# A change to a kernel

A Trainium2 kernel in raw Bass. Each change is traced through the code before it is run; then its result is given, and at the end why.

## The inputs

From the reference program:

~~~python
D_MODEL = 1024
BATCH = 1
SEQ = 1024
DEPTH = 2
DEC_BATCH = 8
DEC_SEQ = 8
PAST_LEN = 4096
PAGE_SIZE = 128
F32 = jnp.float32
EPS = 1e-6
N_EVEN = (DEPTH + 1) // 2
N_ODD = DEPTH // 2
GLA_HEADS = 4
GLA_DK = 64
GLA_DV = 128
GLA_RANK = 16
GLA_TAU = 16.0
GLA_CHUNK = 64
GLA_QK = GLA_HEADS * GLA_DK
GLA_VW = GLA_HEADS * GLA_DV
MLA_HEADS = 8
MLA_NOPE = 64
MLA_ROPE = 32
MLA_V = 64
MLA_QK = MLA_NOPE + MLA_ROPE
MLA_VW = MLA_HEADS * MLA_V
Q_LORA = 384
KV_LORA = 256
ROPE_THETA = 10000.0
Q_BLOCK = 128
EVEN_SPLITS = (GLA_QK, GLA_QK, GLA_VW, GLA_VW, GLA_RANK, Q_LORA, KV_LORA, MLA_ROPE, MLA_VW)
EVEN_IN = sum(EVEN_SPLITS)
EVEN_MIX = GLA_VW + MLA_VW
D_RNN = 1280
RNN_BLOCKS = 10
RNN_BW = D_RNN // RNN_BLOCKS
CONV_W = 4
LRU_C = 8.0
kernel_name = 'hybrid_gla_mla_rglru_step'
~~~

The reference program's inputs, by name, type and shape:

~~~text
x_prompt: float32 [1, 1024, 1024]
x_sample: float32 [8, 8, 1024]
state_gla: float32 [1, 8, 4, 64, 128]
cache_ckv: float32 [1, 320, 128, 256]
cache_kr: float32 [1, 320, 128, 32]
state_rglru_h: float32 [1, 8, 1280]
state_rglru_conv: float32 [1, 8, 3, 1280]
page_table: int32 [8, 32]
ln_even: float32 [1, 1024]
w_in_even: float32 [1, 1024, 2736]
gla_w_f2: float32 [1, 16, 256]
gla_b_f: float32 [1, 256]
gla_out_norm: float32 [1, 128]
mla_q_norm: float32 [1, 384]
mla_kv_norm: float32 [1, 256]
mla_w_uq: float32 [1, 384, 768]
mla_w_ukv: float32 [1, 256, 1024]
mla_qh_norm: float32 [1, 96]
mla_kh_norm: float32 [1, 96]
w_out_even: float32 [1, 1024, 1024]
ln_odd: float32 [1, 1024]
w_in_odd: float32 [1, 1024, 2560]
conv_w: float32 [1, 4, 1280]
conv_b: float32 [1, 1280]
rg_w_a: float32 [1, 10, 128, 128]
rg_b_a: float32 [1, 1280]
rg_w_x: float32 [1, 10, 128, 128]
rg_b_x: float32 [1, 1280]
rg_lambda: float32 [1, 1280]
w_out_odd: float32 [1, 1280, 1024]
~~~

## The kernel

This version passes the check below. Parts that the changes do not touch are left out, as marked.

~~~python
from contextlib import ExitStack
import itertools
import numpy as np
import concourse.bass as bass
from concourse import mybir
F32 = mybir.dt.float32
F32R = mybir.dt.float32r
I32 = mybir.dt.int32
ALU = mybir.AluOpType
ACT = mybir.ActivationFunctionType
X = mybir.AxisListType.X
EPS = 1e-6
P = 128
DM = 1024
KC = DM // P
SEQ = 1024
NB, NT = 8, 8
NS = NB * NT
TOK = SEQ + NS
PT = SEQ // P
TILES = PT + 1
HG, DK, DV, RANK = 4, 64, 128, 16
TAU = 16.0
CH = 64
NCH = SEQ // CH
HM, NOPE, ROPE, VD = 8, 64, 32, 64
QKD = NOPE + ROPE
QL, KVL = 384, 256
QW = HG * DK
# ... lines 30 to 36 left out
PAST, PAGE = 4096, 128
# ... lines 38 to 47 left out
HALVES = (slice(0, 64), slice(64, P))
def rows(t):
    return P if t < PT else NS
def cols(t):
    return slice(t * P, t * P + rows(t))
def over(ap, axis, n):
    a = ap.unsqueeze(axis)
    shape = list(a.shape)
    shape[axis] = n
    return a.broadcast_to(shape)
class Steps:
    def __init__(self, sem):
        self.sem, self.n = sem, 0
# ... lines 61 to 64 left out
class Core:
    def __init__(self, nc, ctx):
        self.nc, self.ctx, self.kept = nc, ctx, {}
# ... lines 68 to 70 left out
        self.pool_steps = Steps(self.sem("pool_steps"))
    def inverse_root(self, pool, x):
        return pool.tensor_tensor(x, x, self.mhalf[0:x.shape[0], :].broadcast_to(list(x.shape)), ALU.pow)
    def sem(self, name):
        handle = self.nc.alloc_semaphore(name=name, num=self.spare.pop(0) if self.spare else None)
        self.own.append(handle)
        return handle
# ... lines 78 to 95 left out
    def sb(self, ctx, name, shape, dt=F32, side="left"):
        return ctx.enter_context(self.nc.sbuf_tensor(name, shape, dt, side=side))
    def ps(self, ctx, name, shape):
        return ctx.enter_context(self.nc.psum_tensor(name, shape, F32))
# ... lines 100 to 103 left out
    def table(ctx, name, shape, rows_of=False):
# ... lines 105 to 127 left out
        step = c.dve_steps
# ... lines 129 to 139 left out
def norm_transpose(c, layer, src, gain, xh, xl, load_constants=None, wait_constants=None, prepare=None):
# ... lines 141 to 143 left out
    with ExitStack() as ctx:
# ... lines 145 to 148 left out
        sq = c.sb(ctx, tag + "sq", [P, DM])
# ... lines 150 to 159 left out
        with nc.Block() as block:
# ... lines 161 to 170 left out
            def _(act):
# ... lines 172 to 176 left out
                def high(t):
                    n = first + t
                    act.wait_ge(gained, n + 1)
                    split_high(act, xh[:, :, cols(t)], whole[:, n % 2, :, 0:rows(t)]).then_inc(high_made, 1)
# ... lines 181 to 195 left out
            def _(dve):
# ... lines 197 to 203 left out
                for t in range(TILES):
# ... lines 205 to 208 left out
                    dve.tensor_tensor(whole[:, n % 2, :, 0:rows(t)], pt[(first + t) % 2][:, :, 0:rows(t)],
                                      over(gain[:, :], 2, rows(t)), ALU.mult).then_inc(gained, 1)
# ... lines 211 to 233 left out
def project_even(c, d, xh, xl, gla_in, qm, km, et):
    first_sem = len(c.own)
    nc = c.nc
    v, qk, fa = gla_in
    RAW, PARTS = 2, 10
    blocks = [(C_Q, 512), (C_V, VW), (C_GA, VW), (C_CQ, QL), (C_CK, KVROW), (C_GB, VW)]
    with ExitStack() as ctx:
# ... lines 241 to 267 left out
        before = {u: n for n, (u, _, _) in enumerate(spilled)}
# ... lines 269 to 275 left out
        with nc.Block() as block:
# ... lines 277 to 287 left out
            def _(dve):
# ... lines 289 to 301 left out
                def floor(i):
                    dve.wait_ge(made, units.index(("f", i)) + 1)
                    dve.tensor_scalar(g[:, :], flat(i), c.b_f[:, i:i + 1], 0.0, ALU.add, ALU.min).then_inc(floored, 1)
# ... lines 305 to 307 left out
                    dve.sem_inc(summed, 1)
# ... lines 309 to 311 left out
                    dve.tensor_tensor(qm[:, i, :], qk[:, i, :], qm[:, i, :], ALU.mult).then_inc(scaled, 1)
                    dve.wait_ge(exped, 4 * i + 2)
                    dve.tensor_tensor(km[:, i, :], qk[:, 2 + i, :], km[:, i, :], ALU.mult).then_inc(scaled, 1)
                    dve.wait_ge(exped, 4 * i + 3)
                    dve.wait_ge(scaled, 4 * i + 2)
                    dve.tensor_tensor(qk[:, i, :], qk[:, i, :], e[:, :], ALU.mult).then_inc(scaled, 1)
# ... lines 318 to 320 left out
                    dve.tensor_tensor(qk[:, 2 + i, :], qk[:, 2 + i, :], end[:, :], ALU.mult).then_inc(scaled, 1)
# ... lines 322 to 329 left out
            def _(pe):
                for u, (b, i) in enumerate(units):
# ... lines 332 to 352 left out
                    else:
                        n = blocks[b][1]
                        for k in range(KC):
# ... lines 356 to 358 left out
                            for part, (x, w) in enumerate(((xh, wh), (xh, wl), (xl, wh))):
                                mm = pe.matmul(z[0:rows(i), 0, 0:n], x[:, k, cols(i)], w[:, m % PARTS, 0:n],
# ... lines 361 to 364 left out
                    if b in last_of and i == last_of[b]:
                        pe.wait_ge(made, u + 1)
                        pe.sem_inc(w_used, 1)
            @block.scalar
            def _(act):
# ... lines 370 to 396 left out
                act.activation(fh[:, KC * RANK:], c.ones[:, :], ACT.Copy, scale=0.0)
# ... lines 398 to 401 left out
                for u, (b, i) in enumerate(units):
# ... lines 403 to 410 left out
                    elif b in (0, "fa"):
                        m = P if b == 0 else RANK
                        dst = qk[:, i, :] if b == 0 else fa[:, :]
                        scale = DK ** -0.5 if b == 0 and i < 2 else 1.0
                        act.activation(dst[:, 0:2 * third].rearrange("p (a n) -> p a n", a=2), z[0:m, 0:2, 0:third],
                                       ACT.Copy, scale=scale)
                        act.activation(dst[:, 2 * third:], z[0:m, 2, 0:TOK - 2 * third], ACT.Copy, scale=scale)\
                           .then_inc(kept, 1)
                    else:
# ... lines 420 to 427 left out
                        done = act.activation(dst, z[0:r, 0, 0:blocks[b][1]], ACT.Silu if b in (2, 5) else ACT.Copy)
                        done.then_inc(kept, 1)
                        if b >= 2:
                            act.wait_ge(kept, u + 1)
                            name, lo, hi = places[b]
                            act.dma_start(d[name][cols(i), lo:hi], dst).then_inc(stored[n % 2], 16)
# ... lines 434 to 441 left out
def gla(c, d, big, ga, v, qk, qm, km, et, cqk, lat):
    first_sem = len(c.own)
    nc = c.nc
    with ExitStack() as ctx:
        csq = c.sb(ctx, "csq", [P, QL])
        cm = c.sb(ctx, "gla_causal", [P, P])
        cms = c.sb(ctx, "gla_causal_s", [NS, NS])
# ... lines 449 to 479 stand in the diff
                for dst, name in ((cm, "gla_causal"), (cms, "gla_causal_s"), (rm, "gla_rows")):
                    sp.dma_start(dst[:, :], d[name]).then_inc(masks_in, 16)
                for t in range(TILES):
# ... lines 483 to 511 stand in the diff
                    mm.then_inc(k_made, 1)
                def updates(t):
                    pe.wait_ge(k_kept, t + 1)
# ... lines 515 to 521 stand in the diff
                            mm = pe.matmul(pu[n % 2][w, h // 2, :], k_tok[s, t % 2, h * DK:(h + 1) * DK],
                                           v[s, t, h * DV:(h + 1) * DV], start=True, stop=True)
# ... lines 524 to 554 stand in the diff
                    if t + 1 < PT:
# ... lines 556 to 577 stand in the diff
                                       v[0:NS, PT, h * DV:(h + 1) * DV], start=True, stop=True)
                    mm.then_inc(u_made, 1)
# ... lines 580 to 590 stand in the diff
                    pool.tensor_tensor(g4, g4, over(c.out_norm[0:rows(t), :], 1, HG), ALU.mult).then_inc(ga_scaled, 1)
                gates(0)
                gates(1)
                for t in range(TILES):
                    if t + 2 < TILES:
                        gates(t + 2)
                    r = r4[0:rows(t), t, :]
                    pool.wait_ge(o_summed, t + 1)
                    c.pool_steps(pool, pool.tensor_scalar(r, r, EPS, None, ALU.add))
                    c.inverse_root(pool, r).then_inc(o_rooted, 1)
                pool.wait_ge(latents_squared, 1)
                c.pool_steps(pool, pool.tensor_scalar(lat[:, 0:PT, 0:2], lat[:, 0:PT, 0:2], EPS, None, ALU.add))
                c.pool_steps(pool, pool.tensor_scalar(lat[0:NS, PT:, 0:2], lat[0:NS, PT:, 0:2], EPS, None, ALU.add))
                for m in (lat[:, 0:PT, 0:2], lat[0:NS, PT:, 0:2]):
                    c.pool_steps(pool, pool.tensor_tensor(m, m, over(c.mhalf[0:m.shape[0], :], 1, m.shape[1])
                                                          .broadcast_to(list(m.shape)), ALU.pow))
            @block.scalar
            def _(act):
                for t in range(TILES):
                    r = rows(t)
                    act.wait_ge(tile_in[t // 3], 96)
                    for i, (a, b) in enumerate(((0, QL), (QL, QL + KVL), (QL + KVL, QL + KVROW))):
                        n = (QL, KVL, QKD)[i]
                        c.act_steps(act, act.activation(csq[0:r, 0:b - a], cqk[0:r, t, a:b], ACT.Square,
# ... lines 615 to 638 stand in the diff
                    step(dve, dve.scalar_tensor_tensor(out=a_sb[0:r, t % 2, 0:HG:2, 0:r], in0=pa[0][0:r, :, 0:r],
                                                       scalar=3e38, in1=over(mask[0:r, :], 1, 2),
                                                       op0=ALU.min, op1=ALU.mult))
# ... lines 642 to 667 stand in the diff
                    dve.tensor_reduce(r4[0:r, t, :], sq[0:r, :].rearrange("p (h n) -> p h n", h=HG), X, ALU.add)\
                       .then_inc(o_summed, 1)
                def finish(t):
                    r = rows(t)
                    dve.wait_ge(o_rooted, t + 1)
# ... lines 673 to 683 stand in the diff
                    keep(t + 1)
                    if t >= 1:
# ... lines 686 to 692 stand in the diff
                        last.then_inc(z_made, 1)
# ... lines 694 to 700 stand in the diff
                last.then_inc(zk_made, 1)
                finish(PT - 1)
                sums(PT)
                dve.wait_ge(o_made, TILES)
                for b in range(NB):
                    state(NCH + b)
                finish(PT)
    c.retire(first_sem)
def rotate(dve, step, out, x, a, b, rot, each=False):
    n, h = x.shape[1], ROPE // 2
    def r(lo, hi):
        return rot[:, :, lo:hi] if each else over(rot[:, lo:hi], 1, n)
# ... lines 713 to 715 left out
    return dve.tensor_tensor(out, a, b, ALU.add)
def mla_heads(c, d, cqk, lat, QT, QS, KT, VB):
    first_sem = len(c.own)
    nc = c.nc
    with ExitStack() as ctx:
# ... lines 721 to 731 left out
        pt = c.ps(ctx, "mla_pt", [P, HM, P])
        pq = c.ps(ctx, "mla_pq", [P, 2, 512])
        pkv = c.ps(ctx, "mla_pkv", [P, 2, 512])
        ph = c.ps(ctx, "mla_ph", [P, HM, P])
# ... lines 736 to 741 left out
        state_out = c.shared("gla_state_out")
        h_summed, h_rooted = c.sem("h_summed"), c.sem("h_rooted")
        def kv4(n):
            return pkv[0:n, :, :].rearrange("p a (h w) -> p a h w", w=NOPE + VD)
        def four(ap):
            return ap.rearrange("p (a h) w -> p a h w", a=2)
# ... lines 748 to 754 stand in the diff
                    sp.wait_ge(cn_made, t + 1)
                    dst = d["ckv_p"][cols(t), :] if t < PT else d["ckv_s"]
                    sp.dma_start(dst, cqk[0:rows(t), t, QL:QL + KVL]).then_inc(ckv_out, 16)
                sp.wait_ge(ckv_out, 16 * TILES)
# ... lines 759 to 810 left out
            @block.gpsimd
            def _(pool):
                for t in range(TILES):
                    pool.wait_ge(h_summed, t + 1)
# ... lines 815 to 821 stand in the diff
                        act.wait_ge(qkv_made, t - 1)
                    act.activation(cT[:, t % 2, :, 0:rows(t)], pt[:, 0:5, 0:rows(t)], ACT.Copy).then_inc(ct_kept, 1)
                def heads(t):
                    act.wait_ge(q_turned, t + 1)
                    act.activation(QT[:, :, cols(t)] if t < PT else QS[:, :, :], ph[0:QKD, :, 0:rows(t)], ACT.Copy)\
                       .then_inc(QT_kept, 1)
                    if t < PT:
                        act.wait_ge(k_turned, t + 1)
                        act.activation(KT[:, :, cols(t)], pt[0:QKD, :, 0:rows(t)], ACT.Copy).then_inc(KT_kept, 1)
                latents(0)
                for t in range(TILES):
# ... lines 833 to 840 left out
                    act.activation(four(q[0:r, t % 2]), pq4, ACT.Copy)
                    act.activation(four(sqq[0:r, :, :]), pq4, ACT.Square, scale=QKD ** -0.5).then_inc(q_kept, 1)
                    if t + 1 < TILES:
                        latents(t + 1)
                    if t < PT:
                        act.activation(VB[0:r, t, :].rearrange("p (a h w) -> p a h w", a=2, w=VD),
                                       kv4(r)[:, :, :, NOPE:], ACT.Copy)
                    act.activation(four(sqk[0:r, :, :]), kv4(r)[:, :, :, 0:NOPE], ACT.Square, scale=QKD ** -0.5)
                    act.activation(four(k[0:r, t % 2, :, 0:NOPE]), kv4(r)[:, :, :, 0:NOPE], ACT.Copy).then_inc(kv_kept, 1)
# ... lines 850 to 853 left out
            def _(dve):
                step = c.dve_steps
                def latents(t):
                    r = rows(t)
                    dve.scalar_tensor_tensor(out=cqk[0:r, t, 0:QL], in0=cqk[0:r, t, 0:QL], scalar=lat[0:r, t, 0:1],
                                             in1=c.q_norm[0:r, :], op0=ALU.mult, op1=ALU.mult)
                    ckv = cqk[0:r, t, QL:QL + KVL]
                    dve.scalar_tensor_tensor(out=ckv, in0=ckv, scalar=lat[0:r, t, 1:2],
# ... lines 862 to 868 stand in the diff
                    step(dve, dve.tensor_tensor(g, cqk[0:r, tt, QL + KVL:], over(c.kh_norm[0:r, NOPE:], 1, n), ALU.mult))
                    step(dve, rotate(dve, step, g, g, ta[0:r, 0:n, :], tb[0:r, 0:n, :], c.rot[0:r, tt, :], True))
                for t in range(TILES):
                    r = rows(t)
# ... lines 873 to 877 left out
                    step(dve, dve.tensor_reduce(rq, sqq[0:r, :, :], X, ALU.add))
                    step(dve, dve.tensor_scalar(rq, rq, EPS, None, ALU.add))
                    dve.wait_ge(kv_kept, t + 1)
                    step(dve, dve.tensor_reduce(rk, sqk[0:r, :, :], X, ALU.add))
                    dve.tensor_scalar(rk, rk, lat[0:r, t, 2:3], EPS, ALU.add, ALU.add).then_inc(h_summed, 1)
                    step(dve, dve.tensor_tensor(qt, qt, over(c.gq[0:r, :], 1, HM), ALU.mult))
                    dve.wait_ge(h_rooted, t + 1)
                    step(dve, dve.tensor_tensor(qt, qt, over(rq, 2, QKD), ALU.mult))
                    step(dve, rotate(dve, step, qt[:, :, NOPE:], qt[:, :, NOPE:], ta[0:r, :, :], tb[0:r, :, :],
                                     c.rot[0:r, t, :]))
                    if t < PT:
                        dve.tensor_tensor(kt[:, :, 0:NOPE], kt[:, :, 0:NOPE], over(rk, 2, NOPE), ALU.mult)
                        step(dve, dve.tensor_tensor(kt[:, :, NOPE:], over(krr[0:r, t, :], 1, HM), over(rk, 2, ROPE),
# ... lines 891 to 897 left out
                    dve.sem_inc(heads_made, 1)
    c.retire(first_sem)
def prompt_attention(c, d, big, QT, KT, VB, gb, wk, nmask):
# ... lines 901 to 906 left out
    last_of = {i: n for n, (i, h) in enumerate(units)}
# ... lines 908 to 920 left out
    with ExitStack() as ctx:
# ... lines 922 to 927 left out
        s = [c.ps(ctx, f"att_s{i}", [P, 2 * 512]) for i in range(2)]
        pt = [c.ps(ctx, f"att_pt{i}", [P, 4, P]) for i in range(2)]
        po = [c.ps(ctx, f"att_po{i}", [P, 512]) for i in range(2)]
# ... lines 931 to 942 left out
        with nc.Block() as block:
# ... lines 944 to 950 left out
            def _(pe):
                def score(n):
# ... lines 953 to 955 left out
                    for e in range(HEADS[i]):
                        for a in range(0, (i + 1) * P, 512):
                            w = min(512, (i + 1) * P - a)
                            mm = pe.matmul(heads(n)[:, e, a:a + w], QT[:, h + e, cols(i)], KT[:, h + e, a:a + w],
# ... lines 960 to 1006 left out
            def _(act):
                def keep_out(i):
                    act.wait_ge(o_turned, PT - i)
                    act.activation(big[:, 4:8, cols(i)], pt[outs[i] % 2][:, :, :], ACT.Copy).then_inc(o_kept, 1)
# ... lines 1011 to 1071 left out
def page_queries(c, d, QS, wk, nmask, WQ, qhl, QR, M, ACC, table, rotp, cp, kr, pages_in):
    first_sem = len(c.own)
    nc = c.nc
    with ExitStack() as ctx:
# ... lines 1076 to 1093 left out
        with nc.Block() as block:
# ... lines 1095 to 1152 left out
            def _(act):
                step = c.act_steps
                act.wait_ge(pe_done, 1)
                act.activation(wkT[:, :, :], p4[0:NOPE, :, :], ACT.Copy).then_inc(act_done, 1)
                act.wait_ge(pe_done, 3)
                step(act, act.activation(ckT[:, :, :], pc[:, 0:2, :], ACT.Copy))
                act.activation(krT[:, :], pc[0:ROPE, 2, :], ACT.Copy).then_inc(act_done, 1)
# ... lines 1160 to 1165 left out
            def _(dve):
                step = c.dve_steps
                dve.tensor_copy(rep[:, :, :, :], over(c.qs_tok[:, :, NOPE:], 2, GP)).then_inc(dve_done, 1)
# ... lines 1169 to 1183 left out
                dve.sem_inc(parts_made, 1)
# ... lines 1185 to 1190 left out
                dve.sem_inc(dve_done, 1)
# ... lines 1192 to 1195 left out
                dve.sem_inc(queries_split, 1)
# ... lines 1197 to 1200 left out
                dve.tensor_tensor(sn[:, :, :].rearrange("p b n -> p (b n)"), sn[:, :, :].rearrange("p b n -> p (b n)"),
                                  nmask[:, :], ALU.add).then_inc(dve_done, 1)
# ... lines 1203 to 1216 left out
def paged(c, d, WQ, qhl, QR, M, ACC, table, rotp, cp, kr, pages_in):
# ... lines 1218 to 1231 left out
    with ExitStack() as ctx:
# ... lines 1233 to 1239 left out
        sq = c.sb(ctx, "sq_p", [P, 2, HM, NOPE])
# ... lines 1241 to 1253 left out
        pk = [c.ps(ctx, f"pg_k{i}", [P, 2, 512]) for i in range(2)]
        prs = c.ps(ctx, "pg_r", [P, 512])
        po = c.ps(ctx, "pg_o", [P, 512])
# ... lines 1257 to 1269 left out
        with nc.Block() as block:
# ... lines 1271 to 1278 left out
            def _(pool):
# ... lines 1280 to 1286 left out
                def keys(g):
# ... lines 1288 to 1300 left out
                    pool.sem_inc(rotated, 1)
# ... lines 1302 to 1310 left out
            def _(pe):
# ... lines 1312 to 1354 left out
                def after(b, l):
                    if l == AT["turn"]:
# ... lines 1357 to 1359 left out
                        pe.transpose(po[0:HQ, 0:P], mg[:, 0, :], c.ident[:, :]).then_inc(max_turned, 1)
                    if l == AT["spread"]:
                        pe.wait_ge(diag_made, b + 1)
                        pe.matmul(po[:, P:P + HQ], c.ones[0:HQ, :], dg[:, :], start=True, stop=True).then_inc(spread, 1)
# ... lines 1364 to 1366 left out
                    if l == AT["fold"]:
                        pe.wait_ge(values_kept, b + 1)
                        pe.matmul(po[0:HQ, 0:KVL + 1], fold[:, :], av[:, :], start=True, stop=True).then_inc(folded, 1)
# ... lines 1370 to 1386 left out
            def _(act):
                def keep_keys(g):
# ... lines 1389 to 1391 left out
                    act.activation(krT[:, g % 2, :], turned_keys, ACT.Copy).then_inc(krT_kept, 1)
                def high(p):
# ... lines 1394 to 1396 left out
                    act.activation(ch[:, p % CS, :, :], pc[p % 2][:, :, :], ACT.Copy).then_inc(high_kept, 1)
                def squares(p):
# ... lines 1399 to 1402 left out
                    act.activation(sq[:, p % 2, :, :].rearrange("p (a h) w -> p a (h w)", a=2), pk[p % 2][:, :, 0:WIDE],
                                   ACT.Square, scale=QKD ** -0.5).then_inc(squared, 1)
                    if l == 0 and b >= 2:
                        act.wait_ge(valued, U * (b - 1))
                    act.activation(s1[:, b % 2, l, :].rearrange("p (a n) -> p a n", a=2), pk[p % 2][:, :, WIDE:WIDE + HQ // 2],
                                   ACT.Copy).then_inc(scores_kept, 1)
                def after(b, l):
# ... lines 1410 to 1416 left out
                    if l == AT["keep"]:
# ... lines 1418 to 1420 left out
                        act.activation(av[:, :], po[:, 0:KVL + 1], ACT.Copy).then_inc(values_kept, 1)
# ... lines 1422 to 1435 left out
            def _(dve):
# ... lines 1437 to 1440 left out
                dve.sem_inc(prepared, 1)
# ... lines 1442 to 1445 left out
                def sums(p):
                    dve.wait_ge(squared, p + 1)
                    dve.tensor_reduce(ss[:, p // NPG % 2, p % NPG, :], sq[:, p % 2, :, :], X, ALU.add).then_inc(summed, 1)
# ... lines 1449 to 1460 left out
                def after(b, l):
# ... lines 1462 to 1482 left out
                    if l in AT["biggest"]:
# ... lines 1484 to 1489 left out
                        else:
# ... lines 1491 to 1494 left out
                            dve.sem_inc(mg_made, 1)
# ... lines 1496 to 1505 left out
                    if l in AT["shift"]:
                        dve.wait_ge(spread, b + 1)
                        part = quarter(s, AT["shift"].index(l))
                        dve.tensor_tensor(part, part, over(po[:, P:P + HQ], 1, Q4), ALU.subtract).then_inc(shifted, 1)
                    if l == AT["add"]:
                        dve.wait_ge(folded, b + 1)
                        dve.wait_ge(corr_made, b + 1)
                        dve.scalar_tensor_tensor(out=ACC[:, b + 1, :], in0=ACC[:, b + 1, :], scalar=corr[:, b % 2:b % 2 + 1],
                                                 in1=po[0:HQ, 0:KVL + 1], op0=ALU.mult, op1=ALU.add).then_inc(added, 1)
# ... lines 1515 to 1529 left out
def finish_even(c, d, big, wk, ACC, w, residual, result, gain, first):
# ... lines 1531 to 1534 left out
    with ExitStack() as ctx:
# ... lines 1536 to 1549 left out
        py = [c.ps(ctx, f"out0_py{i}", [P, 2, 512]) for i in range(2)]
        p4 = c.ps(ctx, "po_4", [P, 2, 512])
        pv = c.ps(ctx, "po_v", [P, 512])
        px = c.ps(ctx, "po_x", [P, 4, NS])
# ... lines 1554 to 1563 left out
        with nc.Block() as block:
# ... lines 1565 to 1645 left out
            def _(act):
                def x(t):
# ... lines 1648 to 1651 left out
                    split_high(act, xh[:, t % 2, :, 0:rows(t)], big[:, :, cols(t)]).then_inc(x_high, 1)
# ... lines 1653 to 1657 left out
                for t in range(TILES):
# ... lines 1659 to 1666 left out
                    act.sem_inc(n_squared, 1)
                    act.wait_ge(n_rooted, t + 1)
                    act.activation(xn[0:r, :], y[0:r, t % 2, :], ACT.Copy, scale=ri[0:r, t:t + 1]).then_inc(normed, 1)
            @block.vector
            def _(dve):
# ... lines 1672 to 1690 left out
                def gains(t):
                    r = rows(t)
                    dve.wait_ge(n_turned, t + 1)
                    dve.tensor_tensor(big[:, :, cols(t)], p4.rearrange("p a (k n) -> p (a k) n", n=P)[:, :, 0:r],
                                      over(gain[:, :], 2, r), ALU.mult).then_inc(gained, 1)
                x(1)
                for t in range(TILES):
# ... lines 1698 to 1706 left out
                    dve.tensor_tensor(y[0:r, t % 2, :], py[t % 2][0:r, :, :].rearrange("p a n -> p (a n)"),
                                      xs[0:r, t % 2, :], ALU.add).then_inc(summed, 1)
# ... lines 1709 to 1714 left out
                    if t == 2:
                        dve.wait_ge(ob_turned, 1)
                        dve.tensor_copy(big[:, 4:8, SEQ:TOK], px[:, :, :]).then_inc(sample_made, 1)
                gains(PT)
def rglru_and_out(c, d, xh, xl, x, yT, first, w8, w, residual, result):
    nc = c.nc
    HIST = CW - 1
    with ExitStack() as ctx:
# ... lines 1723 to 1751 left out
        u_kept, g_kept, conv, a_made = c.sem("u_kept"), c.sem("g_kept"), c.sem("conv"), c.sem("rg_a_made")
# ... lines 1753 to 1778 left out
        with nc.Block() as block:
            @block.sync
            def _(sp):
# ... lines 1782 to 1807 left out
                sp.wait_ge(a_made, 2 * RB)
# ... lines 1809 to 1822 left out
            def _(pool):
# ... lines 1824 to 1840 left out
                pool.tensor_copy(xoh[0][:, 0:LAST, :], yT[:, 0:LAST, cols(0)]).then_inc(x01_high, 1)
                pool.wait_ge(x01_high, 1)
                split_low(pool, xol[0][:, 0:LAST, :], yT[:, 0:LAST, cols(0)], xoh[0][:, 0:LAST, :]).then_inc(x01_low, 1)
# ... lines 1844 to 1847 left out
                pool.tensor_copy(xoh[1][:, 0:LAST, :], yT[:, 0:LAST, cols(1)]).then_inc(x01_high, 1)
                pool.wait_ge(x01_high, 2)
                split_low(pool, xol[1][:, 0:LAST, :], yT[:, 0:LAST, cols(1)], xoh[1][:, 0:LAST, :]).then_inc(x01_low, 1)
# ... lines 1851 to 1903 left out
            def _(act):
# ... lines 1905 to 1914 left out
                with act.Fori(0, RB // 2) as i:
                    for s in range(2):
# ... lines 1917 to 1922 left out
                        act.activation(up[:, HIST + 2 * third:], pz[0][:, 2, 0:last], ACT.Copy).then_inc(u_kept, 1)
# ... lines 1924 to 1933 left out
                        act.activation(a[:, :], r[:, :], ACT.Exp, scale=sp8[:, 0, bass.ds(n, 1)]).then_inc(a_made, 1)
                        act.activation(th[:, :], r[:, :], ACT.Tanh, scale=sp8[:, 1, bass.ds(n, 1)]).then_inc(a_made, 1)
# ... lines 1936 to 1942 left out
                for t in range(2):
                    split_high(act, xoh[t][:, LAST, :], yT[:, LAST, cols(t)]).then_inc(xo_high, 1)
                for t in range(2, TILES):
                    act.wait_ge(made_o, t - 1)
                    split_high(act, xoh[t % 2][:, :, 0:rows(t)], yT[:, :, cols(t)]).then_inc(xo_high, 1)
            @block.vector
            def _(dve):
                step = c.dve_steps
                dve.sem_inc(w_low, 2)
                dve.sem_inc(y_made, 2)
                dve.sem_inc(u_kept, 1)
                dve.sem_inc(g_kept, 1)
                dve.sem_inc(gates, 2)
# ... lines 1956 to 1975 left out
                dve.sem_inc(prep, 1)
# ... lines 1977 to 1979 left out
                def chain(i, s, then=False):
# ... lines 1981 to 2007 left out
                    if then:
                        dve.sem_inc(up_free, 1)
                        for q in range(EARLY, 6):
                            low(q)
                    dve.wait_ge(a_made, 2 * n + 2)
# ... lines 2013 to 2016 left out
                    dve.sem_inc(b_in, 1)
# ... lines 2018 to 2047 left out
                for t in range(2):
                    dve.wait_ge(xo_high, t + 1)
                    split_low(dve, xol[t][:, LAST, :], yT[:, LAST, cols(t)], xoh[t][:, LAST, :]).then_inc(xo_low, 1)
                for t in range(TILES):
# ... lines 2052 to 2056 left out
                    dve.tensor_tensor(y[t % 2][0:m, 0:DM], pz[t % 2][0:m, 0:2, :].rearrange("p a n -> p (a n)"),
                                      res[t % 2][0:m, 0:DM], ALU.add).then_inc(summed, 1)
# ... lines 2059 to 2061 left out
def program(nc, d):
    with ExitStack() as outer:
# ... lines 2064 to 2070 left out
        both = outer.enter_context(ExitStack())
        with ExitStack() as layer:
            constants_of = constants_in_sbuf(c, d, layer)
            with ExitStack() as even:
                lasting = even.enter_context(ExitStack())
                sample = even.enter_context(ExitStack())
                with ExitStack() as m:
                    lat = c.sb(m, "latent_roots", [P, TILES, 3])
                    with ExitStack() as g:
                        v = c.sb(g, "v", [P, TILES, VW])
                        qk = c.sb(g, "qk", [P, 4, TOK])
# ... lines 2082 to 2084 left out
                        et = c.sb(g, "et", [P, 2, NCH + NB])
# ... lines 2086 to 2092 left out
                        big = c.sb(both, "big", [P, KC, TOK], F32, "right")
# ... lines 2094 to 2134 left out
def constants():
# ... lines 2136 to 2141 left out
    pos = np.concatenate([np.arange(SEQ), PAST + np.arange(NS) % NT, np.zeros(P - NS)])
# ... lines 2143 to 2212 left out
~~~

## The check

Each version is built for the chip and then run in the instruction-level simulator with its race detector on. The run must end, and the outputs must be finite and agree with the reference within bounds. A version can fail by a data race, a semaphore race, a deadlock, NaN or inf, wrong values, a read of memory that it has not written, or a refusal by the build. The simulator fills memory that was never written with NaN and refuses most reads of bytes that still belong to an earlier tile. The race detector takes semaphore waits and drains, with what follows from them, as order. Queue order serves between TensorE's matmuls and transposes, except in the row-tile case below; on another engine it does not order a compute instruction's write after an earlier compute instruction's read, whatever the distance. It also counts as data races, when nothing orders them, two engines on one PSUM bank and 32-partition quadrant, reads included; two matmuls from different row tiles of one tiling mode into one bank and quadrant; and two Pool instructions in which different Q7 cores both read or both write the same 16 partitions, the cores being counted from each operand's start partition. A wait on an engine's compute instruction covers its earlier compute instructions. Most reads of SBUF or PSUM bytes last written under another tensor's name are refused, padding included.

## Change 1, to the kernel above

~~~diff
--- before.py
+++ after.py
@@ -449,31 +449,36 @@
         rm = c.sb(ctx, "gla_row_mask", [NS, NB])
         a_sb = c.sb(ctx, "a_sb", [P, 2, HG, P])
         k_tok = c.sb(ctx, "k_tok", [P, 2, QW])
-        S = c.sb(ctx, "S", [P, 4, 2, 2, DV])
-        S0 = c.sb(ctx, "S0", [P, NB, 2, 2, DV])
+        S = c.sb(ctx, "S", [P, 4, 2, DV])
+        S0 = c.sb(ctx, "S0", [P, NB, 2, DV])
         sq = c.sb(ctx, "gla_sq", [P, VW])
         o = c.sb(ctx, "gla_o", [P, 2, VW])
         r4 = c.sb(ctx, "gla_r4", [P, TILES, HG])
         qz = c.sb(ctx, "gla_qz", [P, 2, NB, NS])
         kz = c.sb(ctx, "gla_kz", [NS, NB, QW])
-        pa = [c.ps(ctx, f"pa{i}", [P, 2, P]) for i in range(2)]
-        pk = c.ps(ctx, "pk", [P, QW])
-        pu = [c.ps(ctx, f"pu{i}", [P, 2, DV]) for i in range(2)]
-        pos = [c.ps(ctx, f"po{i}", [P, HG, DV]) for i in range(2)]
-        px = c.ps(ctx, "px", [P, HG, P])
+        pak = [c.ps(ctx, f"pa{i}", [P, 4, P]) for i in range(2)]
+        pa, pk = [z[:, 0:2, :] for z in pak], pak[0][:, 2:4, :].rearrange("p a n -> p (a n)")
+        pu = [c.ps(ctx, f"pu{i}", [P, 4, DV])[:, 0:2, :] for i in range(2)]
+        pos = c.ps(ctx, "gla_po", [P, 2, 2, 512])
         gla_in, masks_in = c.sem("gla_in"), c.sem("gla_masks_in")
-        a_made, a_kept = c.sem("a_made"), c.sem("a_kept")
+        a_kept, inter_made = c.sem("a_kept"), c.sem("gla_inter_made")
         k_made, k_kept = c.sem("k_made"), c.sem("k_kept")
         u_made, s_made = c.sem("u_made"), c.sem("s_made")
         z_made, zk_made = c.sem("z_made"), c.sem("zk_made")
         o_made, o_squared, o_done = c.sem("o_made"), c.sem("o_squared"), c.sem("o_done")
         x_made, x_kept = c.sem("gx_made"), c.sem("gx_kept")
         state_out = c.shared("gla_state_out")
-        s_zeroed, ga_scaled = c.sem("s_zeroed"), c.sem("ga_scaled")
+        q_zeroed, ga_scaled = c.sem("q_zeroed"), c.sem("ga_scaled")
         tile_in = [c.sem(f"gla_tile_in{i}") for i in range(3)]
         o_summed, o_rooted = c.sem("o_summed"), c.sem("o_rooted")
         latents_squared = c.sem("latents_squared")
         NC = NCH + NB
+        def out_of(t):
+            return pos[:, t % 2, :, 0:2 * DV].rearrange("p a (i n) -> p a i n", i=2)
+        def turned_of(t):
+            return pos[:, t % 2, 0, :].rearrange("p (h n) -> p h n", h=HG)
+        def heads_of(ap):
+            return ap.rearrange("p (i a) n -> p a i n", a=2)
         with nc.Block() as block:
             @block.sync
             def _(sp):
@@ -483,29 +488,23 @@
                     r = rows(t)
                     sp.dma_start(ga[0:r, t, :], d["ga"][cols(t), :]).then_inc(tile_in[t // 3], 16)
                     sp.dma_start(cqk[0:r, t, :], d["cqk"][cols(t), :]).then_inc(tile_in[t // 3], 16)
-                sp.wait_ge(s_zeroed, 2)
-                for i, w in enumerate(HALVES):
-                    sp.dma_start(S0[w, :, :, i, :], d["state_gla"][w]).then_inc(gla_in, 16)
+                sp.dma_start(S0[:, :, :, :], d["state_gla"]).then_inc(gla_in, 16)
                 for part in tile_in:
                     sp.wait_ge(part, 96)
                 sp.dma_start(d["kr_p"].rearrange("(t p) n -> p t n", p=P), cqk[:, 0:PT, QL + KVL:]).then_inc(state_out, 16)
                 sp.dma_start(d["kr_s"], cqk[0:NS, PT, QL + KVL:]).then_inc(state_out, 16)
-                sp.wait_ge(s_made, 4 * NC)
-                for i, w in enumerate(HALVES):
-                    sp.dma_start(d["gla_state"][w, 0], S[w, NCH % 4, :, i, :]).then_inc(state_out, 16)
-                    sp.dma_start(d["gla_state"][w, 1:], S0[w, :, :, i, :]).then_inc(state_out, 16)
+                sp.wait_ge(s_made, 2 * NC)
+                sp.dma_start(d["gla_state"][:, 0], S[:, NCH % 4, :, :]).then_inc(state_out, 16)
+                sp.dma_start(d["gla_state"][:, 1:], S0[:, :, :, :]).then_inc(state_out, 16)
             @block.tensor
             def _(pe):
                 def scores(t):
                     if t >= 1:
-                        pe.wait_ge(a_kept, t)
+                        pe.wait_ge(k_kept, t)
                     for h in range(HG):
                         w = HALVES[h % 2]
                         mm = pe.matmul(pa[h % 2][0:rows(t), h // 2, 0:rows(t)], km[w, h // 2, cols(t)],
                                        qm[w, h // 2, cols(t)], start=True, stop=True)
-                    mm.then_inc(a_made, 1)
-                    if t >= 1:
-                        pe.wait_ge(k_kept, t)
                     for i in range(2):
                         mm = pe.transpose(pk[0:rows(t), i * P:(i + 1) * P], qk[:, 2 + i, cols(t)],
                                           c.ident[:, :])
@@ -515,7 +514,7 @@
                     for par in range(2):
                         n = 2 * t + par
                         if n >= 2:
-                            pe.wait_ge(s_made, 4 * (n - 1))
+                            pe.wait_ge(s_made, 2 * (n - 1))
                         s = slice(par * CH, par * CH + CH)
                         for h in range(HG):
                             w = HALVES[h % 2]
@@ -524,31 +523,30 @@
                         mm.then_inc(u_made, 1)
                 def turn(t):
                     pe.wait_ge(o_done, t + 1)
-                    if t >= 1:
-                        pe.wait_ge(x_kept, t)
                     for h in range(HG):
-                        mm = pe.transpose(px[:, h, 0:rows(t)], o[0:rows(t), t % 2, h * DV:(h + 1) * DV],
+                        mm = pe.transpose(turned_of(t)[:, h, 0:rows(t)], o[0:rows(t), t % 2, h * DV:(h + 1) * DV],
                                           c.ident[0:rows(t), 0:rows(t)])
                     mm.then_inc(x_made, 1)
                 scores(0)
                 updates(0)
                 for t in range(PT):
                     scores(t + 1)
-                    po = pos[t % 2]
+                    po = out_of(t)
                     pe.wait_ge(a_kept, t + 1)
                     if t >= 2:
-                        pe.wait_ge(o_done, t - 1)
-                    pe.wait_ge(s_made, 4 * (2 * t + 1))
+                        pe.wait_ge(x_kept, t - 1)
                     for h in range(HG):
-                        pe.matmul(po[:, h, :], a_sb[:, t % 2, h, :], v[:, t, h * DV:(h + 1) * DV],
-                                  start=(h == 0), stop=True, skip_group_check=True)
+                        pe.matmul(po[:, h % 2, h // 2, :], a_sb[:, t % 2, h, :], v[:, t, h * DV:(h + 1) * DV],
+                                  start=(h < 2), stop=True, skip_group_check=True)
+                    pe.wait_ge(s_made, 2 * (2 * t + 1))
                     for par in range(2):
                         n = 2 * t + par
                         if n:
                             for i in range(2):
-                                mm = pe.matmul(po[HALVES[par], 2 * i:2 * i + 2, :],
-                                               qk[:, i, t * P + par * CH:t * P + par * CH + CH],
-                                               S[:, n % 4, i, :, :], start=False, stop=True, skip_group_check=True)
+                                for a, w in enumerate(HALVES):
+                                    mm = pe.matmul(po[HALVES[par], a, i, :],
+                                                   qk[w, i, t * P + par * CH:t * P + par * CH + CH],
+                                                   S[w, n % 4, i, :], start=False, stop=True, skip_group_check=True)
                     mm.then_inc(o_made, 1)
                     if t >= 1:
                         turn(t - 1)
@@ -556,22 +554,25 @@
                         updates(t + 1)
                 pe.wait_ge(a_kept, PT + 1)
                 pe.wait_ge(z_made, 1)
-                po = pos[PT % 2]
-                pe.wait_ge(o_done, PT - 1)
-                pe.wait_ge(gla_in, 32)
+                po = out_of(PT)
+                pe.wait_ge(x_kept, PT - 1)
+                pe.wait_ge(gla_in, 16)
                 for i in range(2):
                     for b in range(NB):
-                        pe.matmul(po[0:NS, 2 * i:2 * i + 2, :], qz[:, i, b, :], S0[:, b, i, :, :],
-                                  start=(i == 0 and b == 0), stop=True, skip_group_check=True)
+                        for a, w in enumerate(HALVES):
+                            mm = pe.matmul(po[0:NS, a, i, :], qz[w, i, b, :], S0[w, b, i, :],
+                                           start=(i == 0 and b == 0), stop=True, skip_group_check=True)
+                mm.then_inc(inter_made, 1)
+                pe.wait_ge(inter_made, 1)
                 for h in range(HG):
-                    mm = pe.matmul(po[0:NS, h, :], a_sb[0:NS, PT % 2, h, 0:NS], v[0:NS, PT, h * DV:(h + 1) * DV],
+                    mm = pe.matmul(po[0:NS, h % 2, h // 2, :], a_sb[0:NS, PT % 2, h, 0:NS], v[0:NS, PT, h * DV:(h + 1) * DV],
                                    start=False, stop=True, skip_group_check=True)
                 mm.then_inc(o_made, 1)
                 turn(PT - 1)
                 pe.wait_ge(zk_made, 1)
                 for b in range(NB):
                     n = NCH + b
-                    pe.wait_ge(s_made, 4 * (n - 1))
+                    pe.wait_ge(s_made, 2 * (n - 1))
                     for h in range(HG):
                         w = HALVES[h % 2]
                         mm = pe.matmul(pu[n % 2][w, h // 2, :], kz[:, b, h * DK:(h + 1) * DK],
@@ -580,11 +581,7 @@
                 turn(PT)
             @block.gpsimd
             def _(pool):
-                c.pool_steps(pool, pool.memset(S[:, :, :, :, :], 0.0))
-                pool.sem_inc(s_zeroed, 1)
-                c.pool_steps(pool, pool.memset(qz[:, :, :, :], 0.0))
-                c.pool_steps(pool, pool.memset(S0[:, :, :, :, :], 0.0))
-                pool.sem_inc(s_zeroed, 1)
+                pool.memset(qz[:, :, :, :], 0.0).then_inc(q_zeroed, 1)
                 def gates(t):
                     g4 = ga[0:rows(t), t, :].rearrange("p (h n) -> p h n", h=HG)
                     pool.wait_ge(tile_in[t // 3], 96)
@@ -615,24 +612,24 @@
                                                         scale=n ** -0.5, accum_out=lat[0:r, t, i:i + 1]))
                     if t == PT:
                         act.sem_inc(latents_squared, 1)
-                    po = pos[t % 2]
                     act.wait_ge(o_made, t + 1)
                     if t >= 1:
                         act.wait_ge(o_summed, t)
-                    act.activation(sq[0:r, :], po[0:r, :, :].rearrange("p h n -> p (h n)"), ACT.Square,
+                    act.activation(sq[0:r, :].rearrange("p (a n) -> p a n", a=2),
+                                   pos[0:r, t % 2, :, 0:2 * DV], ACT.Square,
                                    scale=DV ** -0.5).then_inc(o_squared, 1)
                     if t >= 1:
                         act.wait_ge(x_made, t)
-                        act.activation(big[:, 0:4, cols(t - 1)], px[:, :, 0:P], ACT.Copy).then_inc(x_kept, 1)
+                        act.activation(big[:, 0:4, cols(t - 1)], turned_of(t - 1), ACT.Copy).then_inc(x_kept, 1)
                 act.wait_ge(x_made, TILES)
-                act.activation(big[:, 0:4, cols(PT)], px[:, :, 0:NS], ACT.Copy).then_inc(x_kept, 1)
+                act.activation(big[:, 0:4, cols(PT)], turned_of(PT)[:, :, 0:NS], ACT.Copy).then_inc(x_kept, 1)
             @block.vector
             def _(dve):
                 step = c.dve_steps
                 dve.wait_ge(masks_in, 48)
                 def keep(t):
                     r = rows(t)
-                    dve.wait_ge(a_made, t + 1)
+                    dve.wait_ge(k_made, t + 1)
                     if t >= 2:
                         dve.wait_ge(o_made, t - 1)
                     mask = cm if t < PT else cms
@@ -642,26 +639,24 @@
                     dve.scalar_tensor_tensor(out=a_sb[0:r, t % 2, 1:HG:2, 0:r], in0=pa[1][0:r, :, 0:r], scalar=3e38,
                                              in1=over(mask[0:r, :], 1, 2), op0=ALU.min, op1=ALU.mult)\
                        .then_inc(a_kept, 1)
-                    dve.wait_ge(k_made, t + 1)
                     if t >= 2:
                         dve.wait_ge(u_made, 2 * (t - 1))
                     dve.tensor_copy(k_tok[0:r, t % 2, :], pk[0:r, :]).then_inc(k_kept, 1)
                 def state(n):
                     dve.wait_ge(u_made, n + 1)
                     if n:
-                        dve.wait_ge(s_made, 4 * n)
+                        dve.wait_ge(s_made, 2 * n)
                     if NCH > n >= 4:
                         dve.wait_ge(o_made, (n - 4 + 1) // 2 + 1)
                     for i in range(2):
-                        for hh, w in enumerate(HALVES):
-                            if n == 0:
-                                dve.tensor_copy(S[w, 1, i, hh, :], pu[0][w, i, :]).then_inc(s_made, 1)
-                                continue
-                            old = S[w, n % 4, i, hh, :] if n < NCH else S0[w, n - NCH, i, hh, :]
-                            new = S[w, (n + 1) % 4, i, hh, :] if n < NCH else old
-                            dve.scalar_tensor_tensor(out=new, in0=old, scalar=et[w, i, n:n + 1],
-                                                     in1=pu[n % 2][w, i, :], op0=ALU.mult, op1=ALU.add)\
-                               .then_inc(s_made, 1)
+                        if n == 0:
+                            dve.tensor_copy(S[:, 1, i, :], pu[0][:, i, :]).then_inc(s_made, 1)
+                            continue
+                        old = S[:, n % 4, i, :] if n < NCH else S0[:, n - NCH, i, :]
+                        new = S[:, (n + 1) % 4, i, :] if n < NCH else old
+                        dve.scalar_tensor_tensor(out=new, in0=old, scalar=et[:, i, n:n + 1],
+                                                 in1=pu[n % 2][:, i, :], op0=ALU.mult, op1=ALU.add)\
+                           .then_inc(s_made, 1)
                 def sums(t):
                     r = rows(t)
                     dve.wait_ge(o_squared, t + 1)
@@ -673,11 +668,11 @@
                     dve.wait_ge(ga_scaled, t + 1)
                     if t >= 2:
                         dve.wait_ge(x_made, t - 1)
-                    ov = o[0:r, t % 2, :].rearrange("p (h n) -> p h n", h=HG)
-                    step(dve, dve.tensor_tensor(ov, pos[t % 2][0:r, :, :], over(r4[0:r, t, :], 2, DV), ALU.mult))
+                    ov = heads_of(o[0:r, t % 2, :].rearrange("p (h n) -> p h n", h=HG))
+                    step(dve, dve.tensor_tensor(ov, out_of(t)[0:r],
+                                                over(r4[0:r, t, :].rearrange("p (a i) -> p a i", a=2), 3, DV), ALU.mult))
                     dve.tensor_tensor(o[0:r, t % 2, :], o[0:r, t % 2, :], ga[0:r, t, :], ALU.mult).then_inc(o_done, 1)
                 keep(0)
-                dve.wait_ge(s_zeroed, 1)
                 state(0)
                 state(1)
                 for t in range(PT):
@@ -686,7 +681,7 @@
                         finish(t - 1)
                     sums(t)
                     if t == 0:
-                        dve.wait_ge(s_zeroed, 2)
+                        dve.wait_ge(q_zeroed, 1)
                         for b in range(NB):
                             last = dve.tensor_copy(qz[:, :, b, b * NT:(b + 1) * NT],
                                                    qk[:, 0:2, SEQ + b * NT:SEQ + (b + 1) * NT])
@@ -694,7 +689,7 @@
                     if t + 1 < PT:
                         state(2 * t + 2)
                         state(2 * t + 3)
-                dve.wait_ge(gla_in, 32)
+                dve.wait_ge(gla_in, 16)
                 dve.wait_ge(k_kept, TILES)
                 for b in range(NB):
                     last = dve.tensor_scalar(kz[:, b, :], k_tok[0:NS, PT % 2, :], rm[:, b:b + 1], None, ALU.mult)
@@ -748,7 +743,7 @@
         with nc.Block() as block:
             @block.sync
             def _(sp):
-                sp.wait_ge(state_out, 96)
+                sp.wait_ge(state_out, 64)
                 sp.dma_start(wuq[:, :, :], d["mla_w_uq"].rearrange("(k p) n -> p k n", p=P)).then_inc(wq_in, 16)
                 sp.dma_start(wukv[:, :, :], d["mla_w_ukv"].rearrange("(k p) n -> p k n", p=P)).then_inc(wkv_in, 16)
                 for t in range(TILES):
@@ -815,7 +810,7 @@
                     c.inverse_root(pool, rqk[0:rows(t), t % 2].rearrange("p a h -> p (a h)")).then_inc(h_rooted, 1)
             @block.scalar
             def _(act):
-                act.wait_ge(state_out, 96)
+                act.wait_ge(state_out, 64)
                 def latents(t):
                     act.wait_ge(cn_turned, t + 1)
                     if t >= 2:
@@ -862,7 +857,7 @@
                                              in1=c.kv_norm[0:r, :], op0=ALU.mult, op1=ALU.mult).then_inc(cn_made, 1)
                 latents(0)
                 latents(1)
-                dve.wait_ge(state_out, 96)
+                dve.wait_ge(state_out, 64)
                 for tt, r in ((slice(0, PT), P), (slice(PT, TILES), NS)):
                     n = tt.stop - tt.start
                     g = krr[0:r, tt, :]
~~~

### Trace

1. Hunks in order.
- Allocations: `S`, `S0` lose the zero-padded head axis. `pa` and `pk` share `pak`; `pu` becomes full-bank views; `pos` is `[P, 2, 2, 512]`; `px` goes. `a_made` and `s_zeroed` go; `inter_made` and `q_zeroed` arrive. Views `out_of`, `turned_of`, `heads_of` are added.
- Sync: one load of `S0`, two state stores, `s_made` target 2*NC.
- Tensor: `scores` waits only on `k_kept`; `turn` writes into bank 0 of the tile's own `pos` slot; state products are split by row half; the sample path gains `inter_made`.
- Pool: only `qz` is zeroed.
- Scalar: square and copy read the new views.
- Vector: `keep` waits on `k_made`, `state` has two instructions per chunk, `finish` uses the new layout.
- `mla_heads`: three `state_out` waits go from 96 to 64.

2. PSUM space. `pak` is 2 tensors of 4*128*4 = 2048 bytes, `pu` likewise 2 banks, and `pos` is 2*2*2048 = 8192 bytes. The sum is 4096+4096+8192 = 16384, exactly eight banks. `mla_heads` fills as much (four tensors of 4096), so nothing printed holds a bank outside. SBUF shrinks.

3. Does `pak[0]`, shared by scores and transposed keys, collide? Tensor writes scores h=0,2 to columns 0–255 and the two transposes to 256–511, then `mm.then_inc(k_made, 1)`. `keep(t)` first does `dve.wait_ge(k_made, t + 1)`, so Vector reads nothing before the transposes end. `scores(t+1)` waits `k_kept` t+1, raised by the copy of `pk`, and that covers the earlier reads of `pa`. No group there accumulates, so cleared written-bits lose nothing. Row tiles: even h (rows 0–63) goes to `pak[0]`, odd h to `pak[1]`; the transposes use K=128, another tiling mode.

4. `S` is no longer zeroed: is an unwritten slot read? `state(0)` copies both i into slot 1 from all 128 partitions of `pu[0]`, which h%2 = 0 and 1 have filled half each. The state product is skipped at n=0. Slot 0 is first read at n=4, after `state(3)` wrote (3+1)%4 = 0. The final store reads slot 16%4 = 0, written by `state(15)`. All reads have writers.

5. Count `s_made`: two per chunk, so state(n) ends at 2(n+1). Tile 0 waits 2*(1) = 2: slot 1 ready. Tile 3 waits 14 = state(6) done, and n=6 and n=7 read slots 2 and 3, made by state(5) and state(6). `updates` waits 2(n-1), which is state(n-2), the previous user of that `pu` bank. `state(n)` waits 2n, so state(n-1). Sync waits 2*24 = 48, the total. For slot reuse, state(4) writes slot 1 after `o_made` >= (1)//2+1 = 1, when tile 0 has read it; correct.

6. Prompt output accumulation. h=0 and h=1 start banks 0 and 1 over all four quadrants; h=2,3 find clear bits and overwrite, as the Trainium skill's PSUM page states for a flagless first write after a `first_mm`. The state products then add at `po[HALVES[par], a, i, :]`. Head 2i+a has row half a, column group i, which matches `po[:, h % 2, h // 2, :]`. Can two row tiles meet in one bank? Half a goes only to bank a, so they never do. The intra products use all 128 rows, another mode.

7. Sample tile, slot 0. Here half a again writes bank a, with start at i=0,b=0 in each bank; i=1 columns have clear bits. The intra product has K=64 at partition 0, hence row tile 0, while bank 1 was written from row tile 64: a same-mode conflict is possible. `mm.then_inc(inter_made, 1)` then `pe.wait_ge(inter_made, 1)` separates them. The intra product accumulates with start=False, and the sum is right. In `pu[1]`, n=15 used row tile 64 and n=17 uses row tile 0; n=17 waits s_made 32, after state(15), which waited on that product.

8. Reuse of `pos`. Tile t-2's slot is read by the square, by `finish`, then overwritten by `turn`, then copied with `x_kept`. `turn(t)` waits `o_done` t+1, which follows `finish(t)`, which follows `o_summed` and so the square. Tile t's products wait `x_kept` t-1, the copy of tile t-2. At t=2 that is 1: tile 0's copy, in Scalar's iteration 1. At the sample it is 7: tile 6's copy. Bank 0 never has two engines at once.

9. Does the new wait make a cycle? At t=2 Tensor needs x_kept 1. Scalar's iteration 1 needs o_made 2 and o_summed 1 for the square, then x_made 1; both Tensor signals come in Tensor's iteration 1. `turn(0)` needs finish(0) in Vector's iteration 1, after keep(2), whose k_made 3 comes from scores(2) at the head of Tensor's iteration 1, and u_made 2 and o_made 1 come earlier. State(5) in that iteration needs o_made 2, raised before `turn(0)`. At the end, turn(7) needs finish(7), which follows `zk_made` and needs only k_kept 9, gla_in and o_rooted 8. States 16–23 wait o_made 9, raised before turn(7). finish(8) and turn(8) close the chain. No cycle.

10. Layout in `finish`. `sq` is written as (a i n), so `r4` is indexed a*2+i, and `finish` views it `"p (a i) -> p a i"`. `o` remains in head order, viewed `(i a)`, and `out_of` is a,i,n. All three agree. Each operand has three free dimensions, which the instruction's 3-D patterns hold; only one input is in PSUM.

11. Removed waits. Load of `S0` no longer waits on a memset, and no memset of `S0` is left; its readers wait gla_in 16, one DMA. `S0` is updated after `o_made` TILES. `qz` copies wait `q_zeroed` 1, raised by the memset itself. In `gla`'s printed lines nothing else waits on `a_made` or `s_zeroed`.

12. `state_out`: two `kr` stores and two state stores give 4*16 = 64, which equals the three new waits. Parts of `mla_heads` are left out; a wait there cannot be checked.

13. No fault is found. The riskiest access is the sample's intra product into bank 1 after row tile 64, closed by `pe.wait_ge(inter_made, 1)`; next is `turn` into the output bank, closed by `o_done` and `x_kept`. The forecast is that the version passes.

Verdict before the run: it passes the check (chance of passing: 88 in 100).

### Result

The version passed the check. It also gave the right result on a Trainium2 chip.

## Why change 1 passed

A near version failed with a data race:

~~~text
PsumBankConflict: PSUM bank conflict (core 0): Activation READ(gla_po) and the earlier PE WRITE(gla_po) both use PSUM bank 5, partitions 0-31, and nothing orders them: the earlier instruction is PE instruction #1563 and engine Activation is only synchronized with PE instructions through #1546.
Prior Instruction I-2687 :  PE Matmult out=[dt.float32@gla_po_set+384:[[1024, 128], [1, 128]]] in=[dt.float32@v_set+768:[[4608, 128], [1, 128]], dt.float32@a_sb_set+768:[[1024, 128], [1, 128]]] start_tensor_calc=False stop_tensor_calc=True tile_size=(128, 128) tile_position=(0, 0) 
[cut]
~~~

From that version to this one (the hunks that bear on the fault; 3 others are left out):

~~~diff
--- before.py
+++ after.py
@@ -457,11 +457,10 @@
         qz = c.sb(ctx, "gla_qz", [P, 2, NB, NS])
         kz = c.sb(ctx, "gla_kz", [NS, NB, QW])
-        pa = [c.ps(ctx, f"pa{i}", [P, 2, P]) for i in range(2)]
-        pk = c.ps(ctx, "pk", [P, QW])
-        pu = [c.ps(ctx, f"pu{i}", [P, 2, DV]) for i in range(2)]
-        pos = c.ps(ctx, "gla_po", [P, 2, 2, 2, DV])
-        px = c.ps(ctx, "px", [P, HG, P])
+        pak = [c.ps(ctx, f"pa{i}", [P, 4, P]) for i in range(2)]
+        pa, pk = [z[:, 0:2, :] for z in pak], pak[0][:, 2:4, :].rearrange("p a n -> p (a n)")
+        pu = [c.ps(ctx, f"pu{i}", [P, 4, DV])[:, 0:2, :] for i in range(2)]
+        pos = c.ps(ctx, "gla_po", [P, 2, 2, 512])
         gla_in, masks_in = c.sem("gla_in"), c.sem("gla_masks_in")
-        a_made, a_kept = c.sem("a_made"), c.sem("a_kept")
+        a_kept, inter_made = c.sem("a_kept"), c.sem("gla_inter_made")
         k_made, k_kept = c.sem("k_made"), c.sem("k_kept")
         u_made, s_made = c.sem("u_made"), c.sem("s_made")
@@ -475,4 +474,8 @@
         latents_squared = c.sem("latents_squared")
         NC = NCH + NB
+        def out_of(t):
+            return pos[:, t % 2, :, 0:2 * DV].rearrange("p a (i n) -> p a i n", i=2)
+        def turned_of(t):
+            return pos[:, t % 2, 0, :].rearrange("p (h n) -> p h n", h=HG)
         def heads_of(ap):
             return ap.rearrange("p (i a) n -> p a i n", a=2)
@@ -524,8 +524,6 @@
                 def turn(t):
                     pe.wait_ge(o_done, t + 1)
-                    if t >= 1:
-                        pe.wait_ge(x_kept, t)
                     for h in range(HG):
-                        mm = pe.transpose(px[:, h, 0:rows(t)], o[0:rows(t), t % 2, h * DV:(h + 1) * DV],
+                        mm = pe.transpose(turned_of(t)[:, h, 0:rows(t)], o[0:rows(t), t % 2, h * DV:(h + 1) * DV],
                                           c.ident[0:rows(t), 0:rows(t)])
                     mm.then_inc(x_made, 1)
@@ -534,8 +532,8 @@
                 for t in range(PT):
                     scores(t + 1)
-                    po = pos[:, :, t % 2]
+                    po = out_of(t)
                     pe.wait_ge(a_kept, t + 1)
                     if t >= 2:
-                        pe.wait_ge(o_done, t - 1)
+                        pe.wait_ge(x_kept, t - 1)
                     for h in range(HG):
                         pe.matmul(po[:, h % 2, h // 2, :], a_sb[:, t % 2, h, :], v[:, t, h * DV:(h + 1) * DV],
@@ -557,12 +555,14 @@
                 pe.wait_ge(a_kept, PT + 1)
                 pe.wait_ge(z_made, 1)
-                po = pos[:, :, PT % 2]
-                pe.wait_ge(o_done, PT - 1)
+                po = out_of(PT)
+                pe.wait_ge(x_kept, PT - 1)
                 pe.wait_ge(gla_in, 16)
                 for i in range(2):
                     for b in range(NB):
                         for a, w in enumerate(HALVES):
-                            pe.matmul(po[0:NS, a, i, :], qz[w, i, b, :], S0[w, b, i, :],
-                                      start=(i == 0 and b == 0), stop=True, skip_group_check=True)
+                            mm = pe.matmul(po[0:NS, a, i, :], qz[w, i, b, :], S0[w, b, i, :],
+                                           start=(i == 0 and b == 0), stop=True, skip_group_check=True)
+                mm.then_inc(inter_made, 1)
+                pe.wait_ge(inter_made, 1)
                 for h in range(HG):
                     mm = pe.matmul(po[0:NS, h % 2, h // 2, :], a_sb[0:NS, PT % 2, h, 0:NS], v[0:NS, PT, h * DV:(h + 1) * DV],
@@ -617,11 +617,11 @@
                         act.wait_ge(o_summed, t)
                     act.activation(sq[0:r, :].rearrange("p (a n) -> p a n", a=2),
-                                   pos[0:r, :, t % 2, :, :].rearrange("p a i n -> p a (i n)"), ACT.Square,
+                                   pos[0:r, t % 2, :, 0:2 * DV], ACT.Square,
                                    scale=DV ** -0.5).then_inc(o_squared, 1)
                     if t >= 1:
                         act.wait_ge(x_made, t)
-                        act.activation(big[:, 0:4, cols(t - 1)], px[:, :, 0:P], ACT.Copy).then_inc(x_kept, 1)
+                        act.activation(big[:, 0:4, cols(t - 1)], turned_of(t - 1), ACT.Copy).then_inc(x_kept, 1)
                 act.wait_ge(x_made, TILES)
-                act.activation(big[:, 0:4, cols(PT)], px[:, :, 0:NS], ACT.Copy).then_inc(x_kept, 1)
+                act.activation(big[:, 0:4, cols(PT)], turned_of(PT)[:, :, 0:NS], ACT.Copy).then_inc(x_kept, 1)
             @block.vector
             def _(dve):
@@ -671,5 +670,5 @@
                         dve.wait_ge(x_made, t - 1)
                     ov = heads_of(o[0:r, t % 2, :].rearrange("p (h n) -> p h n", h=HG))
-                    step(dve, dve.tensor_tensor(ov, pos[0:r, :, t % 2, :, :],
+                    step(dve, dve.tensor_tensor(ov, out_of(t)[0:r],
                                                 over(r4[0:r, t, :].rearrange("p (a i) -> p a i", a=2), 3, DV), ALU.mult))
                     dve.tensor_tensor(o[0:r, t % 2, :], o[0:r, t % 2, :], ga[0:r, t, :], ALU.mult).then_inc(o_done, 1)
~~~

The easiest break is Tensor filling one output tile while Scalar or Vector still reads the tile before it. At t=1 nothing makes the intra products follow the square of the tile before: none of Tensor's waits ahead of them, `a_kept` the last, covers it; from t=2 `pe.wait_ge(x_kept, t - 1)` covers the copy of tile t-2 and, ahead of it on Scalar, the square of tile t-1. A prompt tile's state products do follow that square, since their `s_made` wait needs `state(2 * t)`, which Vector runs after `sums(t - 1)`; but neither kind waits for `finish` of the tile before. Separate banks must therefore do it.

`pos = c.ps(ctx, "gla_po", [P, 2, 2, 512])` makes each (t % 2, a) pair 512 fp32, one full 2 KiB bank, and `out_of(t)` stays inside its own slot's two banks.

The near version had `[P, 2, 2, 2, DV]` taken as `pos[:, :, t % 2]`: a bank held 2*2*128 = 512 values for one a, both tile parities together. In the message `gla_po` offset 384 is 256+128: a=0, parity 1, i=1. Offsets 768 in `a_sb` and `v` fit tile 1, head 2. The Scalar read is not named; it is likely the square of tile 0. The bytes were disjoint, but the PSUM page and the message go by bank and 32-partition quadrant.

Four output banks fit because `pk` moved into `pak[0]` and `px` into the output bank. The first reuse is closed by `k_made` and `k_kept`, the second by `o_done` before `turn` and `x_kept` before the slot's next products.

The trace in hindsight. Step 8, with the bank sizes of step 2, decided it: slot reuse is ordered by `o_done` and `x_kept`. The trace never says outright that tiles t and t+1 must lie in different banks because no wait orders tile t+1's intra products after the reads of tile t; step 13 ranks `inter_made` first, though the near version's message concerns the bank layout.

Step 9 is false in "needs only k_kept 9, gla_in and o_rooted 8": `finish(7)` also waits `ga_scaled` 8 and `x_made` 6. Neither makes a cycle, since `turn(5)` and the gates come earlier.

Step 12 left waits in unprinted parts of `mla_heads` open; the pass, with a right result on the chip, settles that doubt for this run. The version without `inter_made` but with the new banks was not run.

To carry over. When a change lays a double-buffered PSUM output out anew, compute the bank of each slot: where no wait orders the write of one slot after reads of the other, the slots must not share a bank and quadrant, even on disjoint columns.
